# A change to a kernel

A Trainium2 kernel in raw Bass. Each change is traced through the code before it is run; then its result is given, and at the end why.

## The inputs

From the reference program:

~~~python
D_MODEL = 2048
BATCH = 1
SEQ = 256
DEPTH = 1
HEAD_DIM = 128
N_HEADS = D_MODEL // HEAD_DIM
MOBA_HEADS = N_HEADS // 2
NSA_HEADS = N_HEADS - MOBA_HEADS
NSA_KV_GROUPS = 2
NSA_REP = NSA_HEADS // NSA_KV_GROUPS
MOBA_WIDTH = MOBA_HEADS * HEAD_DIM
NSA_WIDTH = NSA_HEADS * HEAD_DIM
NSA_KV_WIDTH = NSA_KV_GROUPS * HEAD_DIM
NSA_N_GATES = 3 * NSA_HEADS
IN_COLS = 4 * MOBA_WIDTH + 2 * NSA_WIDTH + 6 * NSA_KV_WIDTH + NSA_N_GATES
MOBA_BLOCK = 256
MOBA_TOPK = 3
MOBA_Q_CHUNK = 32
CMP_BLOCK = 32
CMP_STRIDE = 16
CMP_HIDDEN = 2 * HEAD_DIM
SEL_BLOCK = 64
SEL_TOPK = 8
WINDOW = 512
NSA_Q_CHUNK = 64
ROPE_THETA = 10000.0
EPS = 1e-6
kernel_name = 'hybrid_moba_nsa_layer'
_drawn_inputs = setup_inputs
def setup_inputs(seed: int = 0) -> dict:
    key = jax.random.key(seed)
    ks = jax.random.split(key, 13)
    f32 = jnp.float32
    def nrm(k, shape, fan_in):
        return jax.random.normal(k, shape, f32) * (fan_in ** -0.5)
    x = jax.random.normal(ks[0], (BATCH, SEQ, D_MODEL), f32)
    positions = jnp.broadcast_to(jnp.arange(SEQ, dtype=jnp.int32)[None, :], (BATCH, SEQ))
    w_in = nrm(ks[1], (DEPTH, D_MODEL, IN_COLS), D_MODEL)
    g_norm = 1.0 + 0.01 * jax.random.normal(ks[2], (DEPTH, D_MODEL), f32)
    pe_ck = 0.1 * jax.random.normal(ks[3], (DEPTH, CMP_BLOCK, HEAD_DIM), f32)
    pe_cv = 0.1 * jax.random.normal(ks[4], (DEPTH, CMP_BLOCK, HEAD_DIM), f32)
    w_ck1 = nrm(ks[5], (DEPTH, CMP_BLOCK * HEAD_DIM, CMP_HIDDEN), CMP_BLOCK * HEAD_DIM)
    w_ck2 = nrm(ks[6], (DEPTH, CMP_HIDDEN, HEAD_DIM), CMP_HIDDEN)
    w_cv1 = nrm(ks[7], (DEPTH, CMP_BLOCK * HEAD_DIM, CMP_HIDDEN), CMP_BLOCK * HEAD_DIM)
    w_cv2 = nrm(ks[8], (DEPTH, CMP_HIDDEN, HEAD_DIM), CMP_HIDDEN)
    g_out_moba = 1.0 + 0.01 * jax.random.normal(ks[9], (DEPTH, MOBA_WIDTH), f32)
    g_out_nsa = 1.0 + 0.01 * jax.random.normal(ks[10], (DEPTH, NSA_WIDTH), f32)
    w_out = nrm(ks[11], (DEPTH, D_MODEL, D_MODEL), D_MODEL)
    g_final = 1.0 + 0.01 * jax.random.normal(ks[12], (D_MODEL,), f32)
    return {'x': x, 'positions': positions, 'w_in': w_in, 'g_norm': g_norm,
            'pe_ck': pe_ck, 'pe_cv': pe_cv, 'w_ck1': w_ck1, 'w_ck2': w_ck2,
            'w_cv1': w_cv1, 'w_cv2': w_cv2, 'g_out_moba': g_out_moba,
            'g_out_nsa': g_out_nsa, 'w_out': w_out, 'g_final': g_final}
def setup_inputs(seed=0):
    import zlib
    import numpy as np
    out = dict(_drawn_inputs(seed))
    spreads = {}
    factors = {'g_norm': 4.292,
     'pe_ck': 7.078,
     'g_out_moba': 64.0,
     'g_out_nsa': 64.0,
     'g_final': 33.851,
     'pe_cv': 7.803}
    for name, (base, spread) in spreads.items():
        noise = np.random.default_rng([zlib.crc32(name.encode()), seed]).standard_normal(out[name].shape)
        drawn = base * np.exp(spread * noise) if base else spread * noise
        out[name] = jnp.asarray(drawn.astype(out[name].dtype))
    for name, factor in factors.items():
        out[name] = (out[name] * factor).astype(out[name].dtype)
    return out
~~~

## The kernel

This version passes the check below. Parts that the changes do not touch are left out, as marked.

~~~python
import concourse.bass as bass
from concourse import mybir
from contextlib import ExitStack
S, D, P, HD = 256, 2048, 128, 128
MT = S // P
KT = D // P
NH = 8
HW = NH * HD
CW = 512
UK = 4
UPC = KT // UK
HPC = CW // HD
NG, NGATE = 2, 24
NCMP, CL, CS, CH = 15, 32, 16, 256
SCALE = HD ** -0.5
EPS = 1e-6
NEG = -3.0e38
FLOOR = -1.0e38
HALF = HD // 2
# ... lines 20 to 24 left out
CHUNKS = [("kc", COL_KC, 0), ("kv", COL_KS, 0), ("kv", COL_KW, 1), ("nq", COL_NQ, 0), ("nq", COL_NQ + CW, 1),
# ... lines 26 to 33 left out
PAIRS = [(3, 4), (11, 12), (13, 14), (NC + 2, NC + 3)]
# ... lines 35 to 40 left out
SEVEN = {"P1": ("x", 0, 0, 1, 0, True), "P5": ("s", 2, 1, 0, 1, True), "P6": ("s", 0, 0, 1, 2, False), "P3": ("s", 2, 0, 0, 3, False),
# ... lines 42 to 119 left out
def rope_sums(i):
    return 2 * sum(k in ROPED for k in KINDS[:i + 1])
Q_RAW, Q_MQ, Q_MK = 0, [8, 0], [12, 4]
Q_COS, Q_SIN = 8, 9
TRIG_SLOT = 14
def transpose_rounds():
    out = {}
    for i, (kind, _, n) in enumerate(CHUNKS):
# ... lines 128 to 132 left out
        elif kind == "nq":
            out[s], out[s + 1] = ("raw", (n, 0), i), ("raw", (n, 1), i)
        elif kind in ("mq", "mk"):
# ... lines 136 to 138 left out
ROUNDS = transpose_rounds()
# ... lines 140 to 143 left out
ROUND_NO = {s: n for n, s in enumerate(sorted(ROUNDS))}
def rounds_by(slot):
    return sum(s <= slot for s in ROUNDS)
JOBS = [(20 + 2 * h + i, "nsa", h, 1 - i) for h in range(8) for i in range(2)] + \
# ... lines 148 to 154 left out
def parts(j):
    _, kind, _, m = JOBS[j]
# ... lines 157 to 160 left out
def mask_cols(j, n):
    _, kind, _, m = JOBS[j]
    return (P, 3 * P) if (n if kind == "moba" else m) else (0, P)
def width(j):
    return parts(j)[1][1]
EARLY_AT = [30, 31, 36]
def heads_done(j):
    return sum(ends_head(i) for i in range(j + 1))
# ... lines 169 to 175 stand in the diff
CMP_VALUES_AT = [0, 4]
Y_ROUNDS = {55: [(0, 0, 0)], 56: [(0, 0, 1), (0, 1, 0)], 57: [(0, 1, 1)],
            62: [(1, 0, 0), (1, 0, 1)], 63: [(1, 1, 0), (1, 1, 1)]}
Y_NO = {r: n for n, r in enumerate(r for s in sorted(Y_ROUNDS) for r in Y_ROUNDS[s])}
INV_2PI = 0.15915494309189535
MAGIC = 12582912.0
# ... lines 182 to 185 left out
def build_layer(nc, x, positions, inv_freq, w_in, g_norm, pe_ck, pe_cv, w_ck1, w_ck2, w_cv1, w_cv2,
# ... lines 187 to 189 left out
    with ExitStack() as ctx:
        def sb(name, shape, dt=F32):
            return ctx.enter_context(nc.sbuf_tensor(name, shape, dt))
        def sem(name):
            return ctx.enter_context(nc.semaphore(name))
# ... lines 195 to 199 left out
        Q = sb("Q", [P, 16, S])
        k_hi, k_lo = sb("k_hi", [P, NG, 2, S], F32R), sb("k_lo", [P, NG, 2, S], F32R)
        q_hi, q_lo = ymT_hi, ymT_lo
        acc = Q[:, 0:16, :].rearrange("p a b -> p (a b)").rearrange("p (m d) -> p m d", m=MT)
# ... lines 204 to 207 left out
        nv = sb("nv", [P, 2, MT, 2 * HD])
        rope_a, rope_b = sb("rope_a", [P, MT, CW]), sb("rope_b", [P, MT, CW])
# ... lines 210 to 213 left out
        pT = sb("pT", [P, 2, 512])
        trig = pT[:, 0, :].rearrange("p (a c) -> p a c", a=4)
        crows, grows = pT[:, 1, 0:P], pT[0:16, 1, P:2 * P]
        quarters = pT[:, 1, 0:CH]
        ident = sb("ident", [P, P])
# ... lines 219 to 225 left out
        invf, pos_i, pos_f = sb("invf", [P, HALF]), sb("pos_i", [P, MT], I32), sb("pos_f", [P, MT])
        rope_c, rope_s = sb("rope_c", [P, MT, HD]), sb("rope_s", [P, MT, HD])
# ... lines 228 to 240 left out
        q_blocks = [Q[:, 4 * i:4 * i + 4, :].rearrange("p a t -> p (a t)").rearrange("p (k c) -> p k c", k=2) for i in range(2)]
# ... lines 242 to 246 left out
        q_rows = [Q[:, i:i + 2, :].rearrange("p a t -> p (a t)") for i in (10, 12, 14)]
        mid_homes = [(q_rows[1], q_rows[0], wv[:, 0:CW], q_rows[2]),
                     (rope_b[:, 0, :], rope_a[:, 1, :], rope_a[:, 0, :], rope_b[:, 1, :]),
                     (KV8[:, 0:CW], rope_a[:, 1, :], rope_a[:, 0, :], KV8[:, CW:2 * CW]),
                     (rope_b[:, 0, :], rope_b[:, 1, :], prob[:, 0, :], prob[:, 1, :])]
# ... lines 252 to 257 left out
        proj_b = [[bank(f"proj{i}{m}") for m in range(MT)] for i in range(2)]
        b_s, b_o, b_t, b_p = bank("b_s"), bank("b_o"), bank("b_t"), bank("b_p")
        half_banks = [[b_s, proj_b[1][0]], [b_o, proj_b[1][1]]]
        cmp_banks = [b_p, b_t]
        x_in = [sem(f"x_in{q}") for q in range(5)]
        first_in = [sem(f"first_in{n}") for n in range(FIRST * UK)]
        raw_in = [sem(f"raw_in{i}") for i in range(RAW)]
        ck_in = [sem(f"ck_in{i}") for i in range(2)]
        grow_in, crow_in, trig_in, wg_in, w2_in = sem("grow_in"), sem("crow_in"), sem("trig_in"), sem("wg_in"), sem("w2_in")
        acc_in, gfin_in, out_in = sem("acc_in"), sem("gfin_in"), sem("out_in")
        ident_ok, consts_ok, pool_step = sem("ident_ok"), sem("consts_ok"), sem("pool_step")
        sel_ok, xlo_even, rstd_ok, rope_sum, y_done = sem("sel_ok"), sem("xlo_even"), sem("rstd_ok"), sem("rope_sum"), sem("y_done")
# ... lines 270 to 276 stand in the diff
        pcT_done, pcT_out = sem("pcT_done"), sem("pcT_out")
        crows_T, x_round, unit_used, t_round = sem("crows_T"), sem("x_round"), sem("unit_used"), sem("t_round")
        ck_used, ck_sum, ck2_done = sem("ck_used"), sem("ck_sum"), sem("ck2_done")
        gates_done, gates_sum, last_done = sem("gates_done"), sem("gates_sum"), sem("last_done")
        scores_done, pt_done, pv_done, y_round = sem("scores_done"), sem("pt_done"), sem("pv_done"), sem("y_round")
        hi_ready, xhi_done, sq_done, trig_act = sem("hi_ready"), sem("xhi_done"), sem("sq_done"), sem("trig_act")
        act_read, ck_exp, ck2_out, gate_exp = sem("act_read"), sem("ck_exp"), sem("ck2_out"), sem("gate_exp")
        first_hi, quarters_ok, exp_done, pt_out, y_sq = sem("first_hi"), sem("quarters_ok"), sem("exp_done"), sem("pt_out"), sem("y_sq")
        yhi_done, fin_sq, fin_act = sem("yhi_done"), sem("fin_sq"), sem("fin_act")
        cols_ok, xg_done, lo_ready, dve_read = sem("cols_ok"), sem("xg_done"), sem("lo_ready"), sem("dve_read")
        dve_step, trig_arg, tables_ok = sem("dve_step"), sem("trig_arg"), sem("tables_ok")
        hid_ready, first_lo, gates_ok, xlo_odd = sem("hid_ready"), sem("first_lo"), sem("gates_ok"), sem("xlo_odd")
        s_read, negmax_ok, prob_ready, o_out = sem("s_read"), sem("negmax_ok"), sem("prob_ready"), sem("o_out")
        y_scaled, yg_done, ylo_done, ssf_ok, fin_dve = sem("y_scaled"), sem("yg_done"), sem("ylo_done"), sem("ssf_ok"), sem("fin_dve")
        t_out = sem("t_out")
        blk_in = [sem(f"blk_in{i}") for i in range(4)]
        xs_step, xs_ok, xs_hi_ok, xs_lo_ok = sem("xs_step"), sem("xs_ok"), sem("xs_hi_ok"), sem("xs_lo_ok")
        blk_hi, blk_lo, blk_sum = sem("blk_hi"), sem("blk_lo"), sem("blk_sum")
        mid_added = sem("mid_added")
        mid_done, mid_out, z_ok = sem("mid_done"), sem("mid_out"), sem("z_ok")
        block = ctx.enter_context(nc.Block())
        def x_buf(r):
            q, m = r // 2, r % 2
            return Q[:, q * UK:(q + 1) * UK, m * P:(m + 1) * P]
# ... lines 301 to 308 left out
        def by_head(t, m):
            return t[:, m, :].rearrange("p (h t) -> p h t", h=HPC)
        def early(n):
            if n == 0:
                return Q[:, Q_MQ[0]:Q_MQ[0] + HPC, P:S], q_hi[:, 0:HPC, P:S], q_lo[:, 0:HPC, P:S]
            k0 = Q_MK[0] + 2 * n - 2
            return Q[:, k0:k0 + 2, :], k_hi[:, n - 1, :, :], k_lo[:, n - 1, :, :]
        def late(kind, m):
            tok = slice(m * P, (m + 1) * P)
            if kind == "mq":
                return q_hi[:, HPC:NH, tok], q_lo[:, HPC:NH, tok]
# ... lines 320 to 327 left out
        def block_split(p, n):
            r = RING_NO[("early", "middle", "late")[min(n // 2, 2)], p] % SPL
            ks = slice(2, 4) if n in (1, 3, 5) else slice(0, 2)
# ... lines 331 to 333 left out
        def mid_bank(p, i):
            return proj_b[PAIRS[p][0] % 2][(1, 0, 1, 1)[i]]
# ... lines 336 to 338 left out
        def _(sp):
            def x_quarter(q):
                sp.dma_start(xo[:, :, q * CW:(q + 1) * CW],
                             x[0, :, q * CW:(q + 1) * CW].rearrange("(m p) c -> p m c", p=P)).then_inc(x_in[q], 16)
            def unit(u):
                if u < 2 * FIRST:
                    sp.wait_ge(first_lo, UK * (u - RAW + 1))
                else:
                    sp.wait_ge(lo_ready, u - RAW - FIRST + 1)
                sp.dma_start(w_raw[:, u % RAW], unit_src(u)).then_inc(raw_in[u % RAW], 16)
            def first_unit(u, ks=range(UK)):
                for k in ks:
                    sp.dma_start(w_raw[:, u, k, :], unit_src(u)[:, k, :]).then_inc(first_in[u * UK + k], 16)
            def ck_unit(c):
                if c == 0:
                    sp.wait_ge(sq_done, 2)
                    sp.wait_ge(x_round, x_rounds(7))
                if c >= 2:
                    sp.wait_ge(ck_used, c - 1)
                w = (w_ck1, w_cv1)[c // 4]
                l0 = (c % 4) * 8
                sp.dma_start(xo[:, c % 2, :].rearrange("p (l h) -> p l h", l=8),
                             w[0, l0 * HD:(l0 + 8) * HD, :].rearrange("(l d) h -> d l h", d=HD)).then_inc(ck_in[c % 2], 16)
            sp.dma_start(xo[:, 0, 0:CW], x[0, 0:P, 0:CW]).then_inc(x_in[0], 16)
            first_unit(0, [0, 1])
            sp.dma_start(xo[:, 1, 0:CW], x[0, P:2 * P, 0:CW]).then_inc(x_in[4], 16)
            first_unit(0, [2, 3])
            x_quarter(1)
            for u in range(1, FIRST):
# ... lines 368 to 373 stand in the diff
            with nc.allow_non_contiguous_dma(reason="256 positions"):
                sp.dma_start(pos_i[:, :], positions[0].rearrange("(m p) -> p m", p=P)).then_inc(trig_in, 16)
            sp.dma_start(invf[:, :], inv_freq).then_inc(trig_in, 16)
            ck_next = 0
            def block(p, n):
                c, k0 = PAIRS[p][(1, 0, 0, 1)[n]], (0, 0, 2, 2)[n]
                w, col = (w_in, CHUNKS[c][1]) if c < NC else (w_out, (c - NC) * CW)
                sp.dma_start((blk_b11, blk_b12[p], blk_b22, blk_b21[p])[n],
                             w[0, k0 * P:(k0 + 2) * P, col:col + CW].rearrange("(k p) c -> p k c", p=P)).then_inc(blk_in[n], 16)
            for u in range(RAW, NU):
# ... lines 384 to 386 left out
                if u == 10:
                    sp.wait_ge(gates_done, 1)
                    block(NQ_PAIR, 1)
                    block(NQ_PAIR, 3)
                if u == 12:
                    sp.wait_ge(xs_lo_ok, 1)
# ... lines 393 to 395 left out
                if u == 41:
                    sp.wait_ge(pv_done, NH)
                    block(Z1, 1)
                    block(Z1, 3)
                if u == 42:
                    sp.wait_ge(xs_lo_ok, 2)
                    block(Z1, 2)
                if u == 48:
                    sp.wait_ge(blk_lo, 7 * Z2)
                    for n in range(4):
                        block(Z2, n)
                if u == 59:
                    sp.wait_ge(blk_lo, 7 * OUT_PAIR)
# ... lines 409 to 412 left out
                if u == 63:
                    sp.wait_ge(xs_lo_ok, 3)
                    block(OUT_PAIR, 2)
                if u == RAW:
                    with nc.allow_non_contiguous_dma(reason="24 gate columns"):
                        sp.dma_start(wg[:, :, :], w_in[0, :, COL_G:COL_G + 32].rearrange("(k p) c -> p k c", p=P)).then_inc(wg_in, 16)
                if u == RAW + 1:
                    for n, w in enumerate((w_ck2, w_cv2)):
                        sp.dma_start(w2[:, n, :, :], w[0].rearrange("(t p) d -> p t d", p=P)).then_inc(w2_in, 16)
# ... lines 422 to 424 left out
                if u == 54:
                    sp.wait_ge(scores_done, len(JOBS))
                    sp.wait_ge(mid_done, 3 * OUT_PAIR)
                    sp.dma_start(acc, x[0].rearrange("(m p) c -> p m c", p=P)).then_inc(acc_in, 16)
                if u == 58:
                    sp.wait_ge(dve_read, dve_reads(NC - 1))
                    sp.dma_start(g_fin, g_final.rearrange("(a d) -> a d", a=1).to_broadcast([P, D])).then_inc(gfin_in, 16)
            for m in range(MT):
                for c, done, n in ((2, fin_dve, 1), (0, fin_act, 1), (1, fin_act, 2), (3, fin_dve, 2)):
                    sp.wait_ge(done, 2 * m + n)
                    cols = slice(c * CW, (c + 1) * CW)
                    sp.dma_start(out[0, m * P:(m + 1) * P, cols], acc[:, m, cols]).then_inc(out_in, 16)
            sp.wait_ge(out_in, 64 * MT)
        @block.gpsimd
        def _(pool):
            steps = [0]
            def link(ins):
# ... lines 442 to 451 stand in the diff
                nc.gpsimd.affine_select(out=mask[:, c0:c0 + P], in_=mask[:, c0:c0 + P], compare_op=ALU.is_ge, fill=NEG,
                                        base=0, pattern=[[-1, P]], channel_multiplier=1).then_inc(consts_ok, 1)
            link(nc.gpsimd.memset(sel[:, :], 0.0))
            for n in range(4):
                link(nc.gpsimd.affine_select(out=sel[:, :], in_=sel[:, :], compare_op=ALU.not_equal, fill=1.0, base=-32 * n,
                                             pattern=[[-1, 32]], channel_multiplier=1))
            nc.gpsimd.memset(KV8[:, D:], 0.0).then_inc(sel_ok, 1)
            for r in (2, 4, 6):
                q = r // 2
                pool.wait_ge(xhi_done, x_steps(r))
                ks = slice(q * UK, (q + 1) * UK)
                nc.gpsimd.tensor_tensor(xT_lo[:, ks, 0:P], x_buf(r), xT_hi[:, ks, 0:P].bitcast(F32), ALU.subtract).then_inc(xlo_even, 1)
            pool.wait_ge(sq_done, 2)
            link(nc.gpsimd.tensor_scalar(ssx[:, :], ssx[:, :], 1.0 / D, EPS, ALU.mult, ALU.add))
            nc.gpsimd.tensor_tensor(rstd[:, :], ssx[:, :], half_c[:, :], ALU.pow).then_inc(rstd_ok, 1)
            pool.wait_ge(rstd_ok, 1)
            nc.gpsimd.tensor_scalar(nrstd[:, :], rstd[:, :], -1.0, None, ALU.mult).then_inc(rstd_ok, 1)
            for i, kind in enumerate(KINDS[:NC]):
# ... lines 470 to 476 stand in the diff
                    link(nc.gpsimd.memset(cmask[:, :, :], NEG))
                    link(nc.gpsimd.memset(cmask[:, :, CS:2 * CS], 0.0))
                    for m in range(MT):
                        own = cmask[:, m, CS:2 * CS]
                        nc.gpsimd.affine_select(out=own, in_=own, compare_op=ALU.is_ge, fill=NEG, base=m * P + 1 - CL,
                                                pattern=[[-CS, CS]], channel_multiplier=1).then_inc(cmask_ok, 1)
                if kind in ROPED:
                    w = 2 * HD if kind == "kv" else CW
                    for m in range(MT):
                        pool.wait_ge(dve_read, dve_reads(i - 1) + 2 * (m + 1))
                        nc.gpsimd.tensor_tensor(rope_a[:, m, 0:w], rope_a[:, m, 0:w], rope_b[:, m, 0:w],
                                                ALU.add).then_inc(rope_sum, 1)
                elif kind == "z":
                    n = CHUNKS[i][2]
                    z = (rope_a, rope_b)[n % 2]
                    if n == 0:
                        pool.wait_ge(o_out, 2 * NH)
                    for m in range(MT):
                        pool.wait_ge(z_ok, 2 * n + m + 1)
                        nc.gpsimd.tensor_tensor(xo[:, m, n * CW:(n + 1) * CW], xo[:, m, n * CW:(n + 1) * CW],
                                                z[:, m, :], ALU.mult).then_inc(y_done, 1)
                    if n % 2:
# ... lines 499 to 501 left out
                        link(nc.gpsimd.tensor_scalar(rstdy[:, h, :], rstdy[:, h, :], 1.0 / HW, EPS, ALU.mult, ALU.add))
                        nc.gpsimd.tensor_tensor(rstdy[:, h, :], rstdy[:, h, :], half_c[:, :], ALU.pow).then_inc(rstdy_ok, 1)
            pool.wait_ge(gfin_in, 16)
            for c in range(3):
                for m in range(MT):
                    pool.wait_ge(fin_sq, 2 * c + m + 1)
                    nc.gpsimd.tensor_tensor(acc[:, m, c * CW:(c + 1) * CW], acc[:, m, c * CW:(c + 1) * CW],
                                            g_fin[:, c * CW:(c + 1) * CW], ALU.mult).then_inc(gmul, 1)
            for m in range(MT):
                one = slice(m, m + 1)
# ... lines 512 to 514 left out
        def _(pe):
            def transpose4(bank_, srcs, done):
                for n, src in enumerate(srcs):
                    last = nc.tensor.transpose(bank_[:, n * P:(n + 1) * P], src, ident[:, :])
# ... lines 519 to 536 left out
            def operands(u, m, k):
# ... lines 538 to 542 left out
                tok = slice(m * P, (m + 1) * P)
# ... lines 544 to 549 left out
            def first_product(u, kind, m, k):
                dst, x_hi, x_lo, w_hi_, w_lo_ = operands(u, m, k)
# ... lines 552 to 598 left out
            def seven(p, name):
                of, k0, m, bank_no, n, new = SEVEN[name]
# ... lines 601 to 607 left out
                dst = proj_b[PAIRS[p][bank_no // 2] % 2][bank_no % 2][:, :]
# ... lines 609 to 638 left out
            def round_(slot):
                kind, which, i = ROUNDS[slot]
# ... lines 641 to 715 left out
            def scores(j):
                slot, kind, h, b = JOBS[j]
                pe.wait_ge(t_out, rounds_by(slot - 1))
                if j:
                    pe.wait_ge(s_read, score_reads(j - 1))
                if kind == "nsa":
                    g, m = h // HPC, b
                    pe.wait_ge(nq_lo, 2 * (g + 1))
                    tok = slice(m * P, (m + 1) * P)
                    keys = [k[:, g, :, 0:(m + 1) * P] for k in (k_hi, k_lo)]
                    dst = b_s[:, 0:width(j)].rearrange("p (b t) -> p b t", b=2)
# ... lines 727 to 735 left out
            def cmp_scores(n):
                pe.wait_ge(t_out, rounds_by(CMP_SCORE_SLOT[n] - 1))
# ... lines 738 to 749 left out
            def cmp_T(n):
                pe.wait_ge(pc_ready, n + 1)
                if n:
                    pe.wait_ge(t_out, rounds_by(CMP_T_SLOT[n] - 1))
# ... lines 754 to 757 left out
            def prob_T(j):
# ... lines 759 to 763 left out
                for n in range(width(j) // P):
                    last = nc.tensor.transpose(b_p[:, n * P:(n + 1) * P], prob[:, j % 2, n * P:(n + 1) * P], ident[:, :])
                last.then_inc(pt_done, 1)
            def values(j):
                _, kind, h, b = JOBS[j]
# ... lines 769 to 779 left out
                for m in range(MT):
                    prods = []
                    if kind == "moba":
                        for kt in range(m + 1):
                            prods.append((pT[:, j % 2, (m + kt) * P:(m + kt + 1) * P], mv[:, kt, h * HD:(h + 1) * HD]))
                    else:
                        g = h // 4
                        jm = j - m
                        for br in range(2):
                            for kt in range(m + 1):
                                c = parts(jm)[br][0] + kt * P
                                prods.append((pT[:, jm % 2, c:c + P], nv[:, br, kt, g * HD:(g + 1) * HD]))
# ... lines 792 to 795 left out
            def y_round_(r):
                half, hg, m = r
                n = Y_NO[r]
                pe.wait_ge(y_scaled, 2 * half + m + 1)
                if n == 0:
                    pe.wait_ge(t_out, len(ROUNDS))
                    pe.wait_ge(s_read, score_reads(len(JOBS) - 1))
                    pe.wait_ge(pt_out, len(JOBS))
                    pe.wait_ge(o_out, 2 * NH)
                if n >= 4:
# ... lines 806 to 820 stand in the diff
                        pair_early(p)
                    if slot == MIDDLE[p]:
                        pair_middle(p)
                    if slot == LATE[p]:
                        pair_late(p)
                if unit_at(slot) is not None:
                    unit(unit_at(slot))
                if slot == EARLY[OUT_PAIR]:
                    pair_early(OUT_PAIR)
                if slot == 2:
                    pe.wait_ge(crow_in, 64)
                    pe.wait_ge(xg_early, 2 * UK)
                    nc.tensor.transpose(b_s[:, 0:P], crows, ident[:, :]).then_inc(crows_T, 1)
                if slot in ROUNDS:
# ... lines 835 to 840 left out
                if slot in CK2_SLOT:
                    ck_layer2(CK2_SLOT.index(slot))
# ... lines 843 to 862 left out
        def _(act):
            def hi(u):
                act.wait_ge(raw_in[u % RAW], 16 * (u // RAW))
                act.wait_ge(unit_used, RING_NO["unit", u] - SPL + 1)
                nc.scalar.activation(split_of(u)[0], w_raw[:, u % RAW], ACT.Copy).then_inc(hi_ready, 1)
            def first_hi_(u, ks):
                for k in ks:
                    act.wait_ge(first_in[u * UK + k], 16)
                    nc.scalar.activation(w_hi[:, u, k, :], w_raw[:, u, k, :], ACT.Copy).then_inc(first_hi, 1)
            def x_hi(r):
                q, m = r // 2, r % 2
                act.wait_ge(xg_done, x_steps(r))
                nc.scalar.activation(xT_hi[:, q * UK:(q + 1) * UK, m * P:(m + 1) * P], x_buf(r), ACT.Copy).then_inc(xhi_done, 1)
            def early_src(r, k):
                return half_banks[r][k // 2][:, k % 2 * P:(k % 2 + 1) * P]
            def x1_hi_(half):
                act.wait_ge(x_round, 3 + half)
                act.wait_ge(cols_ok, 1)
                for k in (2 * half, 2 * half + 1):
                    nc.scalar.activation(xT_hi[:, k, P:S], early_src(1, k), ACT.Copy, scale=ccols[:, k:k + 1]).then_inc(x1_hi, 1)
            def early_x_g(r):
                act.wait_ge((x0_lo, x1_lo)[r], UK)
                for k in range(UK):
                    nc.scalar.activation(x_buf(r)[:, k, :], early_src(r, k), ACT.Copy, scale=ccols[:, k:k + 1]).then_inc(xg_early, 1)
            def evac(i):
                kind, _, n = CHUNKS[i]
# ... lines 889 to 891 left out
                for m in range(MT):
# ... lines 893 to 895 left out
                    if kind == "kc":
                        nc.scalar.activation(raw_e[:, m, :], b[:, :], ACT.Copy, scale=rstd[:, m:m + 1]).then_inc(act_read, 1)
                    elif kind == "kv":
                        nc.scalar.activation(nv[:, n, m, :], b[:, 2 * HD:4 * HD], ACT.Copy, scale=rstd[:, m:m + 1]).then_inc(act_read, 1)
                    elif kind == "mv":
                        nc.scalar.activation(mv[:, m, n * CW:(n + 1) * CW], b[:, :], ACT.Copy, scale=rstd[:, m:m + 1]).then_inc(act_read, 1)
            def xs_round(n):
# ... lines 903 to 905 left out
                nc.scalar.activation(xs_hi, xs, ACT.Copy).then_inc(xs_hi_ok, 1)
            def ys_round():
                act.wait_ge(xs_ok, 3)
                act.wait_ge(unit_used, used(UNIT_NO[NC - 1, 2]))
                nc.scalar.activation(ys_hi, ys, ACT.Copy).then_inc(xs_hi_ok, 1)
            def block_hi(p, n):
# ... lines 912 to 919 left out
                nc.scalar.activation(block_split(p, n)[0], block_raw(p, n), ACT.Copy).then_inc(blk_hi, 1)
            def mid_out_(p, i):
# ... lines 922 to 925 left out
                if p == Z1 and i == 0:
                    act.wait_ge(t_round, len(ROUNDS))
# ... lines 928 to 931 left out
                if p == OUT_PAIR:
                    act.wait_ge(y_done, 8)
                    nc.scalar.activation(mid_copy(p, i), mid_bank(p, i)[:, :], ACT.Copy).then_inc(mid_out, 1)
                    return
                m = (0, 1, 0, 1)[i]
                nc.scalar.activation(mid_copy(p, i), mid_bank(p, i)[:, :], ACT.Copy, scale=rstd[:, m:m + 1]).then_inc(mid_out, 1)
            def silu(i):
                n = CHUNKS[i][2]
                for m in range(MT):
                    act.wait_ge(dve_read, dve_reads(i - 1) + m + 1)
# ... lines 942 to 948 stand in the diff
                if kind == "trig":
# ... lines 950 to 957 stand in the diff
                    return
                else:
                    n, m = which
                    first = {"raw": Q_RAW + 4 * n, "mq": Q_MQ[n], "mk": Q_MK[n]}[kind]
                    dst = Q[:, first:first + HPC, m * P:(m + 1) * P]
                    src = b_t[:, :].rearrange("p (h t) -> p h t", h=HPC)
                if is_late(slot):
                    if m == 0:
                        nc.scalar.activation(dst, src, ACT.Copy)
# ... lines 967 to 972 stand in the diff
                nc.scalar.activation(q_hi[:, HPC * n:HPC * (n + 1), m * P:(m + 1) * P], by_head(rope_a, m), ACT.Copy).then_inc(nq_hi, 1)
            def early_hi(n):
                act.wait_ge(t_out, rounds_by((28, 30, 30)[n]))
                act.wait_ge(scores_done, (8, 8, 16)[n])
                nc.scalar.activation(early(n)[1], early(n)[0], ACT.Copy).then_inc(eq_hi, 1)
            def exps(j):
                act.wait_ge(negmax_ok, j + 1)
                b = j % 2
                for n, (c0, c1) in enumerate(parts(j)):
                    last = nc.scalar.activation(prob[:, b, c0:c1], prob[:, b, c0:c1], ACT.Exp, bias=nmx[:, b, n:n + 1],
                                                scale=SCALE, accum_out=sums[:, b, n:n + 1])
                last.then_inc(exp_done, 1)
            def prob_out(j):
                act.wait_ge(pt_done, j + 1)
                nc.scalar.activation(pT[:, j % 2, 0:width(j)], b_p[:, 0:width(j)], ACT.Copy).then_inc(pt_out, 1)
            def cmp_scores_out(n):
# ... lines 989 to 991 left out
                nc.scalar.activation(scT, cmp_banks[n][:, 0:S].rearrange("p (m t) -> p m t", m=MT), ACT.Copy).then_inc(cs_out, 1)
            def cmp_exp(n):
                act.wait_ge(pc_shift, n + 1)
                nc.scalar.activation(pc, pc, ACT.Exp, scale=SCALE).then_inc(pc_exp, 1)
            def cmp_out(n):
# ... lines 997 to 999 left out
                nc.scalar.activation(pcT, cmp_banks[n][:, 0:S].rearrange("p (m t) -> p m t", m=MT), ACT.Copy).then_inc(pcT_out, 1)
            def quarters_out(n):
# ... lines 1002 to 1004 left out
                nc.scalar.activation(quarters, src, ACT.Copy).then_inc(quarters_ok, 1)
            def hidden_exp(kv):
                act.wait_ge(ck_sum, kv + 1)
                nc.scalar.activation(hid_e[:, :, :], b_p[:, 2 * kv * TP:2 * (kv + 1) * TP].rearrange("p (a n) -> p a n", a=2),
                                     ACT.Exp, scale=-1.0).then_inc(ck_exp, 1)
            def ck2_evac(kv):
                act.wait_ge(ck2_done, kv + 1)
                if kv == 0:
                    nc.scalar.activation(kcT[:, :], b_o[:, 0:TP], ACT.Copy).then_inc(ck2_out, 1)
# ... lines 1014 to 1026 left out
            def y_hi(r):
                half, hg, m = r
                dst = (ymT_hi, xT_hi)[half]
# ... lines 1030 to 1032 left out
                nc.scalar.activation(dst[:, hg * HPC:(hg + 1) * HPC, m * P:(m + 1) * P],
                                     pT[:, Y_NO[r] % 2, :].rearrange("p (h t) -> p h t", h=HPC), ACT.Copy).then_inc(yhi_done, 1)
# ... lines 1035 to 1051 left out
            for slot in range(NSLOT):
# ... lines 1053 to 1138 left out
                if slot == GATE_SLOT + 1:
                    act.wait_ge(gates_sum, 1)
                    act.wait_ge(rstd_ok, 2)
                    for m in range(MT):
                        nc.scalar.activation(gate[:, m, :], b_o[:, 384 + m * 32:384 + m * 32 + NGATE], ACT.Exp,
                                             scale=nrstd[:, m:m + 1]).then_inc(gate_exp, 1)
# ... lines 1145 to 1152 left out
            for m in range(MT):
                act.wait_ge(rstdf_ok, m + 1)
                for c in range(2):
                    a = acc[:, m, c * CW:(c + 1) * CW]
                    nc.scalar.activation(a, a, ACT.Copy, scale=rstdf[:, m:m + 1]).then_inc(fin_act, 1)
        @block.vector
        def _(dve):
# ... lines 1160 to 1173 left out
            def x_g(r):
# ... lines 1175 to 1177 left out
                nc.vector.tensor_tensor(x_buf(r), (b_t, b_p)[m][:, :].rearrange("p (k t) -> p k t", k=UK), g, ALU.mult).then_inc(xg_done, 1)
            def x0_hi_(half):
                dve.wait_ge(x_round, half + 1)
                ks = slice(2 * half, 2 * half + 2)
                nc.vector.tensor_tensor(xT_hi[:, ks, 0:P], half_banks[0][half][:, 0:2 * P].rearrange("p (k t) -> p k t", k=2),
                                        ccols[:, ks].unsqueeze(2).to_broadcast([P, 2, P]), ALU.mult).then_inc(x0_hi, 1)
            def x0_lo_(ks):
                for k in ks:
                    dve.wait_ge(x0_hi, k // 2 + 1)
                    nc.vector.scalar_tensor_tensor(xT_lo[:, k, 0:P], half_banks[0][k // 2][:, k % 2 * P:(k % 2 + 1) * P], ccols[:, k:k + 1],
                                                   xT_hi[:, k, 0:P].bitcast(F32), ALU.mult, ALU.subtract).then_inc(x0_lo, 1)
            def x1_lo_(ks):
                for k in ks:
                    dve.wait_ge(x1_hi, 2 * (k // 2) + 2)
                    nc.vector.scalar_tensor_tensor(xT_lo[:, k, P:S], half_banks[1][k // 2][:, k % 2 * P:(k % 2 + 1) * P], ccols[:, k:k + 1],
                                                   xT_hi[:, k, P:S].bitcast(F32), ALU.mult, ALU.subtract).then_inc(x1_lo, 1)
# ... lines 1194 to 1200 left out
            def angles():
# ... lines 1202 to 1204 left out
                for m in range(MT):
                    link(nc.vector.tensor_scalar(trig[:, 0, m * HALF:(m + 1) * HALF], invf[:, :], pos_f[:, m:m + 1], None, ALU.mult))
                link(nc.vector.tensor_scalar(n, ang, INV_2PI, MAGIC, ALU.mult, ALU.add))
                link(nc.vector.tensor_scalar(n, n, MAGIC, None, ALU.subtract))
                link(nc.vector.scalar_tensor_tensor(r, n, -C1, ang, ALU.mult, ALU.add))
                link(nc.vector.scalar_tensor_tensor(r, n, -C2, r, ALU.mult, ALU.add))
                link(nc.vector.scalar_tensor_tensor(r, n, -C3, r, ALU.mult, ALU.add))
                link(nc.vector.tensor_scalar(r, r, PI, -PI, ALU.min, ALU.max))
                link(nc.vector.scalar_tensor_tensor(c, r, -1.0, r, ALU.mult, ALU.max))
                nc.vector.tensor_scalar(c, c, -1.0, 1.5707963267948966, ALU.mult, ALU.add).then_inc(trig_arg, 2)
            def tables():
                dve.wait_ge(trig_act, 2)
                dve.wait_ge(rstd_ok, 1)
                for m in range(MT):
                    sn, cs = trig[:, m, 0:HALF], trig[:, m, HALF:HD]
                    nc.vector.tensor_scalar(rope_c[:, m, 0:HALF], cs, rstd[:, m:m + 1], None, ALU.mult).then_inc(tables_ok, 1)
                    nc.vector.tensor_scalar(rope_c[:, m, HALF:HD], cs, rstd[:, m:m + 1], None, ALU.mult).then_inc(tables_ok, 1)
                    nc.vector.tensor_scalar(rope_s[:, m, 0:HALF], sn, rstd[:, m:m + 1], -1.0, ALU.mult, ALU.mult).then_inc(tables_ok, 1)
                    nc.vector.tensor_scalar(rope_s[:, m, HALF:HD], sn, rstd[:, m:m + 1], None, ALU.mult).then_inc(tables_ok, 1)
            def rope(i):
# ... lines 1225 to 1228 left out
                dve.wait_ge(rope_sum, rope_sums(i - 1))
                if kind == "mq":
                    dve.wait_ge(nq_lo, 4)
                dve.wait_ge(tables_ok, 8)
                for m in range(MT):
                    b = proj_b[i % 2][m][:, 0:nh * HD]
                    heads = b.rearrange("p (h d) -> p h d", h=nh)
                    halves = b.rearrange("p (h a d) -> p h a d", h=nh, a=2)
                    cosb = rope_c[:, m, :].unsqueeze(1).to_broadcast([P, nh, HD])
                    nc.vector.tensor_tensor(rope_a[:, m, 0:nh * HD].rearrange("p (h d) -> p h d", h=nh), heads, cosb,
                                            ALU.mult).then_inc(dve_read, 1)
                    sinb = rope_s[:, m, :].rearrange("p (a d) -> p a d", a=2).unsqueeze(1).to_broadcast([P, nh, 2, HALF])
                    nc.vector.tensor_tensor(rope_b[:, m, 0:nh * HD].rearrange("p (h a d) -> p h a d", h=nh, a=2),
                                            halves[:, :, ::-1, :], sinb, ALU.mult).then_inc(dve_read, 1)
            def nq_rope(slot):
                _, (n, m), i = ROUNDS[slot]
                dve.wait_ge(t_out, ROUND_NO[slot] + 1)
                if n == 0:
                    dve.wait_ge(rope_sum, rope_sums(i))
# ... lines 1248 to 1256 stand in the diff
                hs, tok = slice(HPC * n, HPC * (n + 1)), slice(m * P, (m + 1) * P)
                nc.vector.tensor_tensor(q_lo[:, hs, tok], by_head(rope_a, m), q_hi[:, hs, tok].bitcast(F32), ALU.subtract).then_inc(nq_lo, 1)
            def early_lo(n):
                dve.wait_ge(eq_hi, n + 1)
                src, hi_, lo_ = early(n)
                nc.vector.tensor_tensor(lo_, src, hi_.bitcast(F32), ALU.subtract).then_inc(eq_lo, 1)
            def late_residual(slot):
                kind, (_, m), _ = ROUNDS[slot]
                dve.wait_ge(*((lq_hi, 1) if kind == "mq" else (lk_hi, m + 1)))
                hi_, lo_ = late(kind, m)
                nc.vector.tensor_tensor(lo_, b_t[:, :].rearrange("p (h t) -> p h t", h=HPC), hi_.bitcast(F32), ALU.subtract).then_inc(t_out, 1)
            def k_residual(slot):
                _, n, _ = ROUNDS[slot]
                dve.wait_ge(kv_hi, n + 1)
                nc.vector.tensor_tensor(k_lo[:, :, n, :], b_t[:, :].rearrange("p (g t) -> p g t", g=NG), k_hi[:, :, n, :].bitcast(F32),
                                        ALU.subtract).then_inc(t_out, 1)
            def kc_out(slot):
                _, m, _ = ROUNDS[slot]
                dve.wait_ge(t_round, ROUND_NO[slot] + 1)
                for kv in range(2):
                    src = b_t[:, kv * 2 * P:(kv + 1) * 2 * P].rearrange("p (a l) -> p a l", l=CS)
                    for half in range(2):
                        pe_ = ccols[:, 32 + kv * CL + half * CS:32 + kv * CL + (half + 1) * CS].unsqueeze(1).unsqueeze(1)
                        dst = kvpe[:, kv, half, :, m * P:(m + 1) * P].rearrange("p g (n l) -> p g n l", l=CS)
                        last = nc.vector.tensor_tensor(dst, src.rearrange("p (g n) l -> p g n l", g=NG),
                                                       pe_.to_broadcast([P, NG, P // CS, CS]), ALU.add)
                last.then_inc(t_out, 1)
            def hidden(kv):
# ... lines 1285 to 1287 left out
                nc.vector.tensor_tensor(hidT[:, kv, :, :], b_p[:, 2 * kv * TP:2 * (kv + 1) * TP].rearrange("p (a n) -> p a n", a=2),
                                        hid_e[:, :, :], ALU.mult).then_inc(hid_ready, 1)
# ... lines 1290 to 1293 left out
            def cmp_shift(n):
                dve.wait_ge(ct_done, n + 1)
                dve.wait_ge(cmask_ok, 2)
                link(nc.vector.tensor_tensor(pc, cmp_banks[n][:, S:2 * S].rearrange("p (m h k) -> p m h k", m=MT, h=HPC),
                                             cmask[:, :, CS * (1 - n):CS * (1 - n) + TP].unsqueeze(2).to_broadcast([P, MT, HPC, TP]), ALU.add))
# ... lines 1299 to 1301 left out
                nc.vector.tensor_tensor(pc, pc,
                                        mxc[:, :, :].unsqueeze(3).to_broadcast([P, MT, HPC, TP]), ALU.subtract).then_inc(pc_shift, 1)
            def cmp_norm(n):
# ... lines 1305 to 1309 left out
                nc.vector.tensor_tensor(pc, pc,
                                        sumc[:, :, :].unsqueeze(3).to_broadcast([P, MT, HPC, TP]), ALU.mult).then_inc(pc_ready, 1)
            def row_max(j):
# ... lines 1313 to 1315 left out
                for n, (c0, c1) in enumerate(parts(j)):
                    nc.vector.tensor_tensor_reduce(out=prob[:, j % 2, c0:c1], in0=b_s[:, c0:c1], in1=mask[:, slice(*mask_cols(j, n))],
                                                   scale=1.0, scalar=NEG, op0=ALU.add, op1=ALU.max,
                                                   accum_out=mx[:, j % 2, n:n + 1]).then_inc(s_read, 1)
                dve.wait_ge(s_read, score_reads(j))
                nc.vector.tensor_scalar(nmx[:, j % 2, :], mx[:, j % 2, :], FLOOR, -SCALE,
                                        ALU.max, ALU.mult).then_inc(negmax_ok, 1)
            def normalise(j):
                _, kind, h, b = JOBS[j]
# ... lines 1325 to 1333 left out
            def o_evac(j):
                _, kind, h, _ = JOBS[j]
                col = (0 if kind == "moba" else HW) + h * HD
                dve.wait_ge(pv_done, heads_done(j))
                nc.vector.tensor_copy(xo[:, :, col:col + HD], b_o[:, 0:2 * P].rearrange("p (m d) -> p m d", m=MT)).then_inc(o_out, 1)
            def scaled(i):
# ... lines 1340 to 1347 left out
                for m in range(MT):
                    nc.vector.scalar_tensor_tensor(z[:, m, :], proj_b[i % 2][m][:, :], rstd[:, m:m + 1], copies[m],
                                                   ALU.mult, ALU.add).then_inc(dve_read, 1)
            def nq_sums(i):
# ... lines 1352 to 1357 left out
                for m in range(MT):
                    nc.vector.scalar_tensor_tensor(raw_e[:, m, :], proj_b[i % 2][m][:, :], rstd[:, m:m + 1], copies[m],
                                                   ALU.mult, ALU.add).then_inc(dve_read, 1)
# ... lines 1361 to 1419 left out
            def y_times_g(r):
# ... lines 1421 to 1429 left out
                nc.vector.tensor_tensor(yg, bank_[:, :].rearrange("p (h t) -> p h t", h=HPC),
                                        ccols[:, g0:g0 + HPC].unsqueeze(2).to_broadcast([P, HPC, P]), ALU.mult).then_inc(yg_done, 1)
# ... lines 1432 to 1439 left out
            def residual(c, m):
# ... lines 1441 to 1449 left out
                nc.vector.tensor_tensor(a, proj_b[(NC + c) % 2][m][:, :], a, ALU.add).then_inc(dve_read, 1)
# ... lines 1451 to 1454 left out
            def final(m):
                a = acc[:, m, 3 * CW:4 * CW]
                dve.wait_ge(dve_read, dve_reads(NC + 2) + m + 1)
                nc.vector.tensor_tensor_reduce(out=rope_a[:, m, :], in0=a, in1=a, scale=1.0 / D, scalar=ssf1[:, m:m + 1],
                                               op0=ALU.mult, op1=ALU.add, accum_out=ssf[:, m, 3:4]).then_inc(ssf_ok, 1)
                dve.wait_ge(rstdf_ok, m + 1)
                r = rstdf[:, m:m + 1]
                nc.vector.tensor_scalar(acc[:, m, 2 * CW:3 * CW], acc[:, m, 2 * CW:3 * CW], r, None, ALU.mult).then_inc(fin_dve, 1)
                nc.vector.scalar_tensor_tensor(a, a, r, g_fin[:, 3 * CW:4 * CW], ALU.mult, ALU.mult).then_inc(fin_dve, 1)
            dve.wait_ge(crows_T, 1)
# ... lines 1465 to 1480 left out
            for slot in range(NSLOT):
# ... lines 1482 to 1532 left out
                if slot == 2:
                    dve.wait_ge(crows_T, 2)
                    nc.vector.tensor_copy(ccols[:, KT:], b_s[:, 0:80]).then_inc(cols_ok, 1)
                    dve.wait_ge(cols_ok, 2)
                    angles()
                if slot == 5:
                    tables()
                if slot in ROUNDS and ROUNDS[slot][0] == "kc":
# ... lines 1541 to 1547 stand in the diff
                if slot - 1 in CMP_TOKEN_SLOT:
# ... lines 1549 to 1554 stand in the diff
                    late_residual(slot)
                if slot % UPC == UPC - 1 and slot < NPROJ and KINDS[slot // UPC] in ROPED:
                    rope(slot // UPC)
                if slot - 3 in JOB_AT and ends_head(JOB_AT[slot - 3]):
                    o_evac(JOB_AT[slot - 3])
                if slot in JOB_AT:
                    row_max(JOB_AT[slot])
# ... lines 1562 to 1591 left out
def kernel(**inputs):
# ... lines 1593 to 1596 left out
    freq = 1.0 / (_np.float32(10000.0) ** (_np.arange(0, HD, 2, dtype=_np.float32) / _np.float32(HD)))
# ... lines 1598 to 1608 left out
~~~

## The check

Each version is built for the chip and then run in the instruction-level simulator with its race detector on. The run must end, and the outputs must be finite and agree with the reference within bounds. A version can fail by a data race, a semaphore race, a deadlock, NaN or inf, wrong values, a read of memory that it has not written, or a refusal by the build. The simulator fills memory that was never written with NaN and refuses most reads of bytes that still belong to an earlier tile. The race detector takes semaphore waits and drains, with what follows from them, as order. Queue order serves between TensorE's matmuls and transposes, except in the row-tile case below; on another engine it does not order a compute instruction's write after an earlier compute instruction's read, whatever the distance. It also counts as data races, when nothing orders them, two engines on one PSUM bank and 32-partition quadrant, reads included; two matmuls from different row tiles of one tiling mode into one bank and quadrant; and two Pool instructions in which different Q7 cores both read or both write the same 16 partitions, the cores being counted from each operand's start partition. A wait on an engine's compute instruction covers its earlier compute instructions. Most reads of SBUF or PSUM bytes last written under another tensor's name are refused, padding included.

## Change 1, to the kernel above

~~~diff
--- before.py
+++ after.py
@@ -169,7 +169,7 @@
 CK_SLOT = [7, 7, 10, 10, 13, 13, 15, 15]
 CK_LOAD = [6, 7, 11, 12, 13, 14, 15, 15]
 CK_SUM_SLOT = [11, 16]
-CK2_SLOT = [12, 18]
+CK2_SLOT = [13, 18]
 GATE_SLOT = 4
 TP = 2 * CS
 CMP_SCORE_SLOT, CMP_TOKEN_SLOT, CMP_T_SLOT = [18, 26], [19, 27], [21, 31]
@@ -270,7 +270,7 @@
         rstdy_ok, rstdf_ok = sem("rstdy_ok"), sem("rstdf_ok")
         crow_pad = sem("crow_pad")
         eq_hi, eq_lo, lq_hi, lk_hi = sem("eq_hi"), sem("eq_lo"), sem("lq_hi"), sem("lk_hi")
-        nq_parts, nq_rot, nq_hi, nq_lo, kv_hi = sem("nq_parts"), sem("nq_rot"), sem("nq_hi"), sem("nq_lo"), sem("kv_hi")
+        nq_swap, nq_parts, nq_rot, nq_hi, nq_lo, kv_hi = [sem("nq_swap0"), sem("nq_swap1")], sem("nq_parts"), sem("nq_rot"), sem("nq_hi"), sem("nq_lo"), sem("kv_hi")
         x0_hi, x0_lo, x1_hi, x1_lo, xg_early = sem("x0_hi"), sem("x0_lo"), sem("x1_hi"), sem("x1_lo"), sem("xg_early")
         gmul, pad_ok, cmask_ok = sem("gmul"), sem("pad_ok"), sem("cmask_ok")
         cs_done, cs_out, ct_done, cs_read, pc_shift, pc_exp, pc_ready = sem("cs_done"), sem("cs_out"), sem("ct_done"), sem("cs_read"), sem("pc_shift"), sem("pc_exp"), sem("pc_ready")
@@ -368,6 +368,7 @@
                 first_unit(u)
                 x_quarter(u + 1)
             sp.wait_ge(crow_pad, 1)
+            sp.wait_ge(crows_T, 1)
             for r0, src in ((0, g_out_moba[0].rearrange("(k p) -> k p", p=P)), (8, g_out_nsa[0].rearrange("(k p) -> k p", p=P)),
                             (16, pe_ck[0]), (48, pe_cv[0])):
                 sp.dma_start(crows[r0:r0 + src.shape[0], :], src).then_inc(crow_in, 16)
@@ -442,10 +443,10 @@
                 steps[0] += 1
                 ins.then_inc(pool_step, 1)
                 pool.wait_ge(pool_step, steps[0])
+            nc.gpsimd.memset(crows, 0.0).then_inc(crow_pad, 1)
             link(nc.gpsimd.memset(ident[:, :], 0.0))
             nc.gpsimd.affine_select(out=ident[:, :], in_=ident[:, :], compare_op=ALU.not_equal, fill=1.0, base=0,
                                     pattern=[[-1, P]], channel_multiplier=1).then_inc(ident_ok, 1)
-            nc.gpsimd.memset(pT[:, 1, 0:P], 0.0).then_inc(crow_pad, 1)
             nc.gpsimd.memset(half_c[:, :], -0.5)
             link(nc.gpsimd.memset(mask[:, :], 0.0))
             for c0 in (0, 2 * P):
@@ -470,7 +471,7 @@
                 if kind == "nq":
                     n = CHUNKS[i][2]
                     for m in range(MT):
-                        pool.wait_ge(nq_parts, 3 * (2 * n + m + 1))
+                        pool.wait_ge(nq_parts, 2 * (2 * n + m + 1))
                         nc.gpsimd.tensor_tensor(rope_a[:, m, :], rope_a[:, m, :], rope_b[:, m, :], ALU.add).then_inc(nq_rot, 1)
                 if i == 1:
                     nc.gpsimd.memset(vpad[:, :, :], 0.0).then_inc(pad_ok, 1)
@@ -806,15 +807,16 @@
                     pe.wait_ge(yg_done, n - 3)
                 transpose4((b_t, b_s, b_p, b_o)[n % 4], [xo[:, m, half * HW + (hg * HPC + h) * HD:half * HW + (hg * HPC + h + 1) * HD]
                                    for h in range(HPC)], y_round)
-            def keep_busy(n):
+            def keep_busy(n, tile):
                 for _ in range(n):
-                    nc.tensor.matmul(proj_b[1][1][:, 0:P], ident[:, :], ident[:, :], start=True, stop=True)
+                    nc.tensor.matmul(proj_b[1][1][:, 0:P], tile, tile, start=True, stop=True)
+            pe.wait_ge(crow_pad, 1)
+            keep_busy(8, crows)
             pe.wait_ge(ident_ok, 1)
-            keep_busy(6)
             pe.wait_ge(grow_in, 16)
             nc.tensor.transpose(b_p[:, 0:KT], grows, ident[0:KT, 0:KT]).then_inc(crows_T, 1)
             x_round_(0)
-            keep_busy(2)
+            keep_busy(1, ident[:, :])
             for slot in range(LAST):
                 for p in range(len(PAIRS)):
                     if slot == EARLY[p] and p != OUT_PAIR:
@@ -942,7 +944,7 @@
                     z = (rope_a, rope_b)[n % 2][:, m, :]
                     nc.scalar.activation(z, z, ACT.Silu).then_inc(z_ok, 1)
             def round_out(slot):
-                kind, which, _ = ROUNDS[slot]
+                kind, which, i = ROUNDS[slot]
                 if kind == "kc":
                     return
                 act.wait_ge(t_round, ROUND_NO[slot] + 1)
@@ -950,8 +952,8 @@
                     sn, cs = b_t[0:HALF, 0:S], b_t[HALF:HD, 0:S]
                     nc.scalar.activation(Q[0:HALF, Q_COS, :], cs, ACT.Copy)
                     nc.scalar.activation(Q[HALF:HD, Q_COS, :], cs, ACT.Copy)
-                    nc.scalar.activation(Q[0:HALF, Q_SIN, :], sn, ACT.Copy)
-                    nc.scalar.activation(Q[HALF:HD, Q_SIN, :], sn, ACT.Copy, scale=-1.0).then_inc(t_out, 1)
+                    nc.scalar.activation(Q[0:HALF, Q_SIN, :], sn, ACT.Copy, scale=-1.0)
+                    nc.scalar.activation(Q[HALF:HD, Q_SIN, :], sn, ACT.Copy).then_inc(t_out, 1)
                     return
                 if kind == "kv":
                     nc.scalar.activation(k_hi[:, :, which, :], b_t[:, :].rearrange("p (g t) -> p g t", g=NG), ACT.Copy).then_inc(kv_hi, 1)
@@ -967,6 +969,14 @@
                     nc.scalar.activation(late(kind, m)[0], src, ACT.Copy).then_inc(lq_hi if kind == "mq" else lk_hi, 1)
                     return
                 nc.scalar.activation(dst, src, ACT.Copy).then_inc(t_out, 1)
+                if kind == "raw":
+                    if n == 0:
+                        act.wait_ge(rope_sum, rope_sums(i))
+                    else:
+                        act.wait_ge(nq_rot, m + 1)
+                    act.wait_ge(t_out, ROUND_NO[slot] + 1)
+                    for to, of in ((slice(0, HALF), slice(HALF, HD)), (slice(HALF, HD), slice(0, HALF))):
+                        act.dma_start(by_head(rope_b, m)[to], dst[of]).then_inc(nq_swap[m], 16)
             def q_round(slot):
                 _, (n, m), _ = ROUNDS[slot]
                 act.wait_ge(nq_rot, 2 * n + m + 1)
@@ -1248,9 +1258,9 @@
                 raw, tok = Q[:, Q_RAW + HPC * n:Q_RAW + HPC * (n + 1), m * P:(m + 1) * P], slice(m * P, (m + 1) * P)
                 nc.vector.tensor_tensor(by_head(rope_a, m), raw, Q[:, Q_COS, tok].unsqueeze(1).to_broadcast([P, HPC, P]),
                                         ALU.mult).then_inc(nq_parts, 1)
-                for to, of in ((slice(0, HALF), slice(HALF, HD)), (slice(HALF, HD), slice(0, HALF))):
-                    nc.vector.tensor_tensor(by_head(rope_b, m)[to], raw[of],
-                                            Q[of, Q_SIN, tok].unsqueeze(1).to_broadcast([HALF, HPC, P]), ALU.mult).then_inc(nq_parts, 1)
+                dve.wait_ge(nq_swap[m], 32 * (n + 1))
+                nc.vector.tensor_tensor(by_head(rope_b, m), by_head(rope_b, m), Q[:, Q_SIN, tok].unsqueeze(1).to_broadcast([P, HPC, P]),
+                                        ALU.mult).then_inc(nq_parts, 1)
             def q_residual(slot):
                 _, (n, m), _ = ROUNDS[slot]
                 dve.wait_ge(nq_hi, 2 * n + m + 1)
@@ -1541,7 +1551,7 @@
                     kc_out(slot)
                 if slot in ROUNDS and ROUNDS[slot][0] == "kv":
                     k_residual(slot)
-                if slot - 1 in ROUNDS and ROUNDS[slot - 1][0] == "raw":
+                if slot - 1 in ROUNDS and ROUNDS[slot - 1][:2] in (("raw", (0, 0)), ("raw", (0, 1))):
                     nq_rope(slot - 1)
                 if slot - 2 in ROUNDS and ROUNDS[slot - 2][0] == "raw":
                     q_residual(slot - 2)
@@ -1549,6 +1559,8 @@
                     cmp_norm(CMP_TOKEN_SLOT.index(slot - 1))
                 if slot - 1 in JOB_AT:
                     normalise(JOB_AT[slot - 1])
+                if slot - 1 in ROUNDS and ROUNDS[slot - 1][:2] in (("raw", (1, 0)), ("raw", (1, 1))):
+                    nq_rope(slot - 1)
                 if slot in EARLY_AT:
                     early_lo(EARLY_AT.index(slot))
                 if is_late(slot):
~~~

### Trace

1. The diff in order.
- `CK2_SLOT` first entry 12 to 13: PE call of `ck_layer2(0)`, bank b_o.
- Semaphores: `nq_swap` is a list of two.
- SP: `sp.wait_ge(crows_T, 1)` before the four `crows` DMAs.
- Pool: memset of `crows` becomes its first instruction; `nq_parts` threshold 3 to 2 per round.
- PE: `keep_busy(n, tile)`; eight matmuls on `crows` before `ident_ok`, later one on `ident`; bank proj_b[1][1].
- ACT `round_out`: keeps `i`; the minus sign moves to Q_SIN rows 0:64; raw rounds issue two DMAs from Q into rope_b.
- DVE `nq_rope`: two half multiplies become one in place, behind `nq_swap`.
- DVE slot loop: group 1's `nq_rope` moves behind `normalise`.

2. Semaphore line. Six names stand left: nq_swap, nq_parts, nq_rot, nq_hi, nq_lo, kv_hi. Right: one list and five `sem(...)`. The unpacking matches, and the list entries have distinct names.

3. Do the first matmuls read unwritten memory? `crows` is `pT[:, 1, 0:P]`. The memset covers 128 partitions by 128 columns under the same tensor, and PE has `pe.wait_ge(crow_pad, 1)`. Both operands are fp32 in SBUF and the product is zero, hence finite. The target proj_b[1][1][:, 0:P] is 512 bytes of one bank with start=True, as before. `ident` is first used after `pe.wait_ge(ident_ok, 1)`. The later `keep_busy(1, ident[:, :])` stands where the old second call stood.

4. New hazard: the `crows` DMAs overwrite what PE reads. SP now waits crows_T >= 1. That increment sits on the transpose of `grows`, queued on PE behind the eight matmuls. The Trainium skill's TensorE page says MATMULs start and complete in program order, so their reads are over. `crows_T` is incremented by PE alone in the printed code; value 2 comes at slot 2.

5. Can that SP wait close a cycle? The transpose needs crow_pad (Pool's first instruction), ident_ok (Pool, no wait but its own link) and grow_in 16. The DMA for `grows` is not among SP's printed lines ahead of the wait, nor at Pool's start; its issuer is left out. Both x halves of the first quarter, first_unit and x_quarter calls are issued ahead of the wait, so x_round_(0) has its data. No printed line makes the transpose depend on SP past the wait.

6. Pool neighbours. The memset of `crows` writes columns 0:128 of pT half 1; `grows` is columns 128:256. The following memset goes to `ident`. Nothing overlaps, and `link` still counts from 1.

7. Signs. Old: rope_b[0:64] = raw[64:128] * Q_SIN[64:128], and those rows were negated. New: the DMA puts raw[64:128] into rope_b[0:64], multiplied by Q_SIN[0:64], now `scale=-1.0`; rope_b[64:128] gets raw[0:64] times positive sine. Both give -sin on the low half and +sin on the high half. The increment of t_out stays on the last ACT write of the trig round. No other printed reader of Q_SIN exists.

8. Does the DMA read raw before ACT has written it? `act.wait_ge(t_out, ROUND_NO[slot] + 1)` follows the copy that increments t_out. If earlier rounds all counted, round k brings t_out to k+1, so the wait needs this copy's completion. ACT's issue order alone is not relied on.

9. WAR on rope_b, group 0. Chunks 1 and 2 are kv, so rope_sums(3) = 2 * 2 = 4. Both Pool adds per chunk for m = 0, 1 make 4, and each follows DVE's writes through dve_read. ACT waits 4 before writing rope_b[m].
Group 1: m = 0 waits nq_rot 1, m = 1 waits nq_rot 2. Pool's (0, m) add reads rope_b[m] and bears that increment, after DVE's in-place write through nq_parts. Closed by `act.wait_ge(nq_rot, m + 1)`.

10. Counts of nq_swap[m]. Two DMAs of 16 give 32 for n = 0 and 64 for n = 1; the waits are `32 * (n + 1)`. Could n = 1 completions meet the wait for 32? They are issued after nq_rot m+1, which follows DVE's passage of that wait. Full totals are awaited, so the DMA page's warning about two transfers on one semaphore does not bite.

11. nq_parts. Each nq_rope now increments twice. Pool waits 2, 4, 6, 8 for (0,0), (0,1), (1,0), (1,1). Four calls give 8; the last wait is met exactly.

12. Shapes: `by_head(rope_b, m)[to]` and `dst[of]` are [64, 4, 128], fp32, last dim contiguous, partition in dim 0. ACT is an HWDGE issuer. The new multiply is [128, 4, 128] with both SBUF inputs starting at partition 0, output equal to its first input.

13. Later overwriting of Q rows 0 to 7: the DMA reads end before nq_swap, which leads through nq_parts and nq_rot to ACT's q_round wait. `rope` for mq has `dve.wait_ge(nq_lo, 4)`, so rope_b is free then. The (3, 4) pair's middle copies use q_rows 10 to 15 and wv, not rope_b.

14. DVE order. Group 0 stays ahead of normalise. For group 1, normalise of the preceding slot's job comes first. JOBS begin at slot 20. A cycle would need ACT to run q_round for (1, m) ahead of the exps that this normalise awaits: q_round needs nq_rot 3 or 4, which needs the moved nq_rope. The ACT slot order and the raw slots' base are left out, so this is not settled. q_residual for (1, 0) now precedes nq_rope(1, 1); it needs nq_hi 3, from nq_rot 3 and nq_parts 6, already supplied by earlier calls.

15. ACT's own new stalls: group 0 needs only Pool's kv adds; group 1 needs nq_rope(0, m), whose swap was issued in an earlier round. No cycle shows.

16. CK2_SLOT. Units c = 4, 5 share slot 13. Would `ck_layer2(0)` behind them upset an open group or b_p? hidden reads b_p columns, while ck2_evac reads b_o[:, 0:TP]. The bodies of the ck units and the layer-2 waits are left out. What is printed shows later consumers (cmp_scores at 18) still behind slot 13.

17. Weighing. No printed fault stands. The riskiest new access is the ACT-issued DMA into rope_b, closed by rope_sum 4, nq_rot m+1 and the nq_swap totals. Residual doubt: ACT's hidden order against the moved nq_rope (a deadlock), and the bank of the ck units at slot 13. The forecast is a pass.

Verdict before the run: it passes the check (chance of passing: 76 in 100).

### Result

The version passed the check. It also gave the right result on a Trainium2 chip.

## Why change 1 passed

A near version failed with a semaphore race:

~~~text
SemaphoreRace: Activation (I-3379) increments semaphore 145:nq_swap from 32 to 48 and is not ordered after DVE (I-4127)'s wait for it >= 32, which can be met by Activation (I-3368) (incremented it to 16), Activation (I-3369) (incremented it to 32) and also by Activation (I-3369) (incremented it to 32) and this update: on hardware the wait may pass after either.
~~~

From that version to this one:

~~~diff
--- before.py
+++ after.py
@@ -271,5 +271,5 @@
         crow_pad = sem("crow_pad")
         eq_hi, eq_lo, lq_hi, lk_hi = sem("eq_hi"), sem("eq_lo"), sem("lq_hi"), sem("lk_hi")
-        nq_swap, nq_parts, nq_rot, nq_hi, nq_lo, kv_hi = sem("nq_swap"), sem("nq_parts"), sem("nq_rot"), sem("nq_hi"), sem("nq_lo"), sem("kv_hi")
+        nq_swap, nq_parts, nq_rot, nq_hi, nq_lo, kv_hi = [sem("nq_swap0"), sem("nq_swap1")], sem("nq_parts"), sem("nq_rot"), sem("nq_hi"), sem("nq_lo"), sem("kv_hi")
         x0_hi, x0_lo, x1_hi, x1_lo, xg_early = sem("x0_hi"), sem("x0_lo"), sem("x1_hi"), sem("x1_lo"), sem("xg_early")
         gmul, pad_ok, cmask_ok = sem("gmul"), sem("pad_ok"), sem("cmask_ok")
@@ -977,5 +977,5 @@
                     act.wait_ge(t_out, ROUND_NO[slot] + 1)
                     for to, of in ((slice(0, HALF), slice(HALF, HD)), (slice(HALF, HD), slice(0, HALF))):
-                        act.dma_start(by_head(rope_b, m)[to], dst[of]).then_inc(nq_swap, 16)
+                        act.dma_start(by_head(rope_b, m)[to], dst[of]).then_inc(nq_swap[m], 16)
             def q_round(slot):
                 _, (n, m), _ = ROUNDS[slot]
@@ -1259,5 +1259,5 @@
                 nc.vector.tensor_tensor(by_head(rope_a, m), raw, Q[:, Q_COS, tok].unsqueeze(1).to_broadcast([P, HPC, P]),
                                         ALU.mult).then_inc(nq_parts, 1)
-                dve.wait_ge(nq_swap, 32 * (2 * n + m + 1))
+                dve.wait_ge(nq_swap[m], 32 * (n + 1))
                 nc.vector.tensor_tensor(by_head(rope_b, m), by_head(rope_b, m), Q[:, Q_SIN, tok].unsqueeze(1).to_broadcast([P, HPC, P]),
                                         ALU.mult).then_inc(nq_parts, 1)
~~~

The weakest place is the swap count. For n = 0 the printed waits before ACT's DMAs of m = 0 and of m = 1 are on `t_round`, `rope_sum` and `t_out` only. No printed line makes the m = 1 pair wait until DVE has passed its m = 0 wait, or until the m = 0 pair has completed.

With one `nq_swap`, DVE waited for 32 while the next DMA could already raise the value. The message shows this: I-3368 and I-3369 bring it to 16 and 32, I-3379 takes it from 32 to 48, and I-4127's wait for 32 can be met by I-3368 and I-3369, or by I-3369 and I-3379. I-3379 is likely the first DMA of round (0, 1). The Trainium skill's DMA page gives the chip's reason: two DMAs in flight on one semaphore can fill each other's count, so a wait may pass before the data has landed.

With `nq_swap[m]`, each wait `32 * (n + 1)` totals everything issued so far on that semaphore: two DMAs make 32, four make 64. The n = 1 pair on the same semaphore follows `act.wait_ge(nq_rot, m + 1)`. Pool's add gives that after `nq_parts` reaches 2(m + 1), which DVE gives only after passing its wait for 32. The same chain protects `rope_b[m]` from being overwritten early. Simulator and chip runs both passed.

The trace in hindsight. Step 10 decided it: totals 32 and 64 on each semaphore, with the n = 1 DMAs behind `nq_rot` m + 1, hence behind DVE's passage of the wait. It did not spell out that separate semaphores for m = 0 and m = 1 are what makes this true; the near version shows it. Steps 5, 14 and 16 rested partly on left-out lines: the issuer of the `grows` DMA, ACT's slot order, and the ck bodies. The pass settles the deadlock doubts of 5 and 14 and the `CK2_SLOT` doubt of 16 for this build; the right result on the chip agrees.

To carry over. When a change moves data by DMAs from several rounds, check for each wait that every increment of that semaphore which it does not count is ordered after that wait, or after the increments that it counts.
